# PEER query and expert-table stage: splitting the residual (lo) computation of streamed weight halves between VectorE and GpSimd

A Trainium2 kernel in raw Bass, reviewed for correctness before it was run.

## The reference

~~~python
import math
import jax, jax.numpy as jnp
from jax import lax
import numpy as np
D_MODEL = 2048
BATCH = 1
SEQ = 512
DEPTH = 1
DEC_BATCH = 8
DEC_SEQ = 8
PAST_LEN = 1024
PAGE_SIZE = 128
HEAD_DIM = 128
POOL_WINDOWS = (2, 4, 8, 16)
POOL_GROUPS = len(POOL_WINDOWS)
POOL_GROUP_WIDTH = D_MODEL // 16
POOL_WIDTH = POOL_GROUPS * POOL_GROUP_WIDTH
POOL_STATE = max(POOL_WINDOWS) - 1
FOX_HEADS = D_MODEL // 256
FOX_WIDTH = FOX_HEADS * HEAD_DIM
MEM_HEADS = 4
MEM_WIDTH = MEM_HEADS * HEAD_DIM
N_MEM = 256
N_BRANCH = 3
IN_COLS = POOL_WIDTH + 3 * FOX_WIDTH + FOX_HEADS + MEM_WIDTH + N_BRANCH * D_MODEL
Q_BLOCK = 128
FORGET_BIAS = 3.0
PEER_HEADS = 8
PEER_N_KEYS = 128
PEER_N_EXPERTS = PEER_N_KEYS * PEER_N_KEYS
PEER_KEY_DIM = 256
PEER_HALF = PEER_KEY_DIM // 2
PEER_TOPK = 16
PEER_BLOCK = 128
RMS_EPS = 1e-6
kernel_name = "pool_fox_mem_peer_hybrid_step"
F32 = jnp.float32
def rms_norm(x, g):
    xf = x.astype(F32)
    y = xf * lax.rsqrt(jnp.mean(xf * xf, axis=-1, keepdims=True) + RMS_EPS)
    return (y * g.astype(F32)).astype(x.dtype)
def split_in(z, b_f):
    B, T, _ = z.shape
    o = 0
    u_pool = z[..., o:o + POOL_WIDTH]; o += POOL_WIDTH
    q = z[..., o:o + FOX_WIDTH].reshape(B, T, FOX_HEADS, HEAD_DIM); o += FOX_WIDTH
    k = z[..., o:o + FOX_WIDTH].reshape(B, T, FOX_HEADS, HEAD_DIM); o += FOX_WIDTH
    v = z[..., o:o + FOX_WIDTH].reshape(B, T, FOX_HEADS, HEAD_DIM); o += FOX_WIDTH
    f_logit = z[..., o:o + FOX_HEADS]; o += FOX_HEADS
    q_mem = z[..., o:o + MEM_WIDTH].reshape(B, T, MEM_HEADS, HEAD_DIM); o += MEM_WIDTH
    gates = z[..., o:].reshape(B, T, N_BRANCH, D_MODEL)
    logf = jax.nn.log_sigmoid(f_logit.astype(F32) + b_f.astype(F32))
    return u_pool, q, k, v, logf, q_mem, gates
def pool_mix(u_full, n_prefix, pos0, pool_w, pool_scale):
    B, L, _ = u_full.shape
    T = L - n_prefix
    uf = u_full.astype(F32).reshape(B, L, POOL_GROUPS, POOL_GROUP_WIDTH)
    cs = jnp.concatenate([jnp.zeros_like(uf[:, :1]), jnp.cumsum(uf, axis=1)], axis=1)
    r = n_prefix + jnp.arange(T)
    pos = pos0 + jnp.arange(T)
    win = jnp.array(POOL_WINDOWS, jnp.int32)
    lo = jnp.maximum(r[:, None] + 1 - win[None, :], 0)
    cnt = jnp.minimum(pos[:, None] + 1, win[None, :]).astype(F32)
    gidx = jnp.arange(POOL_GROUPS)[None, :]
    win_sum = cs[:, r + 1] - cs[:, lo, gidx]
    pooled = win_sum / cnt[None, :, :, None] - uf[:, n_prefix:]
    y = jnp.einsum('btgc,gcd->btgd', pooled.astype(u_full.dtype), pool_w)
    y = y * pool_scale.reshape(POOL_GROUPS, POOL_GROUP_WIDTH)
    return y.reshape(B, T, POOL_WIDTH)
def fox_prompt(q, k, v, logf):
    B, S, H, Dh = q.shape
    scale = Dh ** -0.5
    c = jnp.cumsum(logf, axis=1)
    c_k = c.transpose(0, 2, 1)
    nb = S // Q_BLOCK
    qb = q.reshape(B, nb, Q_BLOCK, H, Dh).transpose(1, 0, 2, 3, 4)
    cb = c.reshape(B, nb, Q_BLOCK, H).transpose(1, 0, 3, 2)
    kpos = jnp.arange(S)
    def block(args):
        qi, ci, i = args
        s = jnp.einsum('bqhd,bkhd->bhqk', qi, k, preferred_element_type=F32) * scale
        s = s + ci[..., None] - c_k[:, :, None, :]
        qpos = i * Q_BLOCK + jnp.arange(Q_BLOCK)
        s = jnp.where(kpos[None, :] <= qpos[:, None], s, -jnp.inf)
        p = jax.nn.softmax(s, axis=-1).astype(v.dtype)
        return jnp.einsum('bhqk,bkhd->bqhd', p, v)
    o = lax.map(block, (qb, cb, jnp.arange(nb)))
    return o.transpose(1, 0, 2, 3, 4).reshape(B, S, H * Dh)
def fox_sample(q, k_new, v_new, logf_new, k_past, v_past, logf_past):
    B, T, H, Dh = q.shape
    P = k_past.shape[1]
    scale = Dh ** -0.5
    c = jnp.cumsum(jnp.concatenate([logf_past.astype(F32), logf_new], axis=1), axis=1)
    bias = c[:, P:].transpose(0, 2, 1)[..., None] - c.transpose(0, 2, 1)[:, :, None, :]
    s_past = jnp.einsum('bqhd,bkhd->bhqk', q, k_past, preferred_element_type=F32)
    s_new = jnp.einsum('bqhd,bkhd->bhqk', q, k_new, preferred_element_type=F32)
    s = jnp.concatenate([s_past, s_new], axis=-1) * scale + bias
    causal = jnp.arange(T)[None, :] <= jnp.arange(T)[:, None]
    mask = jnp.concatenate([jnp.ones((T, P), bool), causal], axis=1)
    s = jnp.where(mask, s, -jnp.inf)
    p = jax.nn.softmax(s, axis=-1).astype(v_new.dtype)
    o = (jnp.einsum('bhqk,bkhd->bqhd', p[..., :P], v_past)
         + jnp.einsum('bhqk,bkhd->bqhd', p[..., P:], v_new))
    return o.reshape(B, T, H * Dh)
def mem_kv(mem, g, w_k, w_v):
    B, M, _ = mem.shape
    mn = rms_norm(mem, g)
    mk = (mn @ w_k).reshape(B, M, MEM_HEADS, HEAD_DIM)
    mv = (mn @ w_v).reshape(B, M, MEM_HEADS, HEAD_DIM)
    return mk, mv
def mem_attend(q, mk, mv):
    B, T, H, Dh = q.shape
    s = jnp.einsum('bqhd,bmhd->bhqm', q, mk, preferred_element_type=F32) * (Dh ** -0.5)
    p = jax.nn.softmax(s, axis=-1).astype(mv.dtype)
    return jnp.einsum('bhqm,bmhd->bqhd', p, mv).reshape(B, T, H * Dh)
def merge(b_pool, b_fox, b_mem, gates, w_up_pool, w_up_fox, w_up_mem, w_out):
    g = jax.nn.sigmoid(gates.astype(F32)).astype(b_pool.dtype)
    m = (g[..., 0, :] * (b_pool @ w_up_pool)
         + g[..., 1, :] * (b_fox @ w_up_fox)
         + g[..., 2, :] * (b_mem @ w_up_mem))
    return m @ w_out
def peer_ffn(h, w_q, subkeys, u, v):
    B, T, D = h.shape
    n = B * T
    xt = h.reshape(n, D)
    q = (xt @ w_q).reshape(n, PEER_HEADS, 2, PEER_HALF)
    s = jnp.einsum('nhpd,hpkd->nhpk', q, subkeys, preferred_element_type=F32)
    s_top, i_top = lax.top_k(s, PEER_TOPK)
    cand = s_top[:, :, 0, :, None] + s_top[:, :, 1, None, :]
    cand_idx = i_top[:, :, 0, :, None] * PEER_N_KEYS + i_top[:, :, 1, None, :]
    best, sel = lax.top_k(cand.reshape(n, PEER_HEADS, PEER_TOPK * PEER_TOPK), PEER_TOPK)
    eidx = jnp.take_along_axis(cand_idx.reshape(n, PEER_HEADS, -1), sel, axis=-1)
    gate = jax.nn.softmax(best, axis=-1).astype(h.dtype)
    E = PEER_HEADS * PEER_TOPK
    eidx = eidx.reshape(n, E)
    gate = gate.reshape(n, E)
    pad = (-n) % PEER_BLOCK
    xp = jnp.pad(xt, ((0, pad), (0, 0)))
    ip = jnp.pad(eidx, ((0, pad), (0, 0)))
    gp = jnp.pad(gate, ((0, pad), (0, 0)))
    nb = (n + pad) // PEER_BLOCK
    def block(args):
        xb, ib, gb = args
        a = jax.nn.gelu(jnp.einsum('ted,td->te', u[ib], xb), approximate=False)
        return jnp.einsum('te,ted->td', gb * a, v[ib])
    out = lax.map(block, (xp.reshape(nb, PEER_BLOCK, D), ip.reshape(nb, PEER_BLOCK, E),
                          gp.reshape(nb, PEER_BLOCK, E)))
    return out.reshape(nb * PEER_BLOCK, D)[:n].reshape(B, T, D)
def setup_inputs(seed: int = 0) -> dict:
    key = jax.random.key(seed)
    ks = jax.random.split(key, 32)
    nrm = lambda k, shape, s=1.0: jax.random.normal(k, shape, F32) * s
    n_pages = PAST_LEN // PAGE_SIZE
    n_used = DEC_BATCH * n_pages
    n_phys = (5 * n_used + 3) // 4
    page_table = jax.random.permutation(ks[0], n_phys)[:n_used].reshape(DEC_BATCH, n_pages).astype(jnp.int32)
    D = D_MODEL
    return {
        "x_prompt": nrm(ks[1], (BATCH, SEQ, D)),
        "x_sample": nrm(ks[2], (DEC_BATCH, DEC_SEQ, D)),
        "cache_k": nrm(ks[3], (DEPTH, n_phys, PAGE_SIZE, FOX_HEADS, HEAD_DIM)),
        "cache_v": nrm(ks[4], (DEPTH, n_phys, PAGE_SIZE, FOX_HEADS, HEAD_DIM)),
        "cache_logf": jax.nn.log_sigmoid(FORGET_BIAS + nrm(ks[5], (DEPTH, n_phys, PAGE_SIZE, FOX_HEADS))),
        "state_pool": nrm(ks[6], (DEPTH, DEC_BATCH, POOL_STATE, POOL_WIDTH)),
        "cache_mem_k": nrm(ks[7], (DEPTH, DEC_BATCH, N_MEM, MEM_HEADS, HEAD_DIM)),
        "cache_mem_v": nrm(ks[8], (DEPTH, DEC_BATCH, N_MEM, MEM_HEADS, HEAD_DIM)),
        "page_table": page_table,
        "mem_prompt": nrm(ks[9], (BATCH, N_MEM, D)),
        "norm_mix_g": 1.0 + nrm(ks[10], (DEPTH, D), 0.1),
        "w_in": nrm(ks[11], (DEPTH, D, IN_COLS), D ** -0.5),
        "b_f": FORGET_BIAS + nrm(ks[12], (DEPTH, FOX_HEADS), 0.1),
        "pool_w": nrm(ks[13], (DEPTH, POOL_GROUPS, POOL_GROUP_WIDTH, POOL_GROUP_WIDTH), POOL_GROUP_WIDTH ** -0.5),
        "pool_scale": 1.0 + nrm(ks[14], (DEPTH, POOL_WIDTH), 0.1),
        "mem_norm_g": 1.0 + nrm(ks[15], (DEPTH, D), 0.1),
        "w_mem_k": nrm(ks[16], (DEPTH, D, MEM_WIDTH), D ** -0.5),
        "w_mem_v": nrm(ks[17], (DEPTH, D, MEM_WIDTH), D ** -0.5),
        "w_up_pool": nrm(ks[18], (DEPTH, POOL_WIDTH, D), POOL_WIDTH ** -0.5),
        "w_up_fox": nrm(ks[19], (DEPTH, FOX_WIDTH, D), FOX_WIDTH ** -0.5),
        "w_up_mem": nrm(ks[20], (DEPTH, MEM_WIDTH, D), MEM_WIDTH ** -0.5),
        "w_out": nrm(ks[21], (DEPTH, D, D), D ** -0.5),
        "norm_ffn_g": 1.0 + nrm(ks[22], (DEPTH, D), 0.1),
        "w_peer_q": nrm(ks[23], (DEPTH, D, PEER_HEADS * PEER_KEY_DIM), D ** -0.5),
        "peer_subkeys": nrm(ks[24], (DEPTH, PEER_HEADS, 2, PEER_N_KEYS, PEER_HALF), PEER_HALF ** -0.5),
        "peer_u": nrm(ks[25], (DEPTH, PEER_N_EXPERTS, D), D ** -0.5),
        "peer_v": nrm(ks[26], (DEPTH, PEER_N_EXPERTS, D), PEER_HEADS ** -0.5),
        "norm_final_g": 1.0 + nrm(ks[27], (D,), 0.1),
    }
def reference(x_prompt, x_sample, cache_k, cache_v, cache_logf, state_pool, cache_mem_k, cache_mem_v,
              page_table, mem_prompt, norm_mix_g, w_in, b_f, pool_w, pool_scale, mem_norm_g, w_mem_k,
              w_mem_v, w_up_pool, w_up_fox, w_up_mem, w_out, norm_ffn_g, w_peer_q, peer_subkeys,
              peer_u, peer_v, norm_final_g):
    xp = x_prompt
    kp_l, vp_l, fp_l, pp_l, mkp_l, mvp_l = [], [], [], [], [], []
    for layer in range(DEPTH):
        xn = rms_norm(xp, norm_mix_g[layer])
        u_pool, q, k, v, logf, q_mem, gates = split_in(xn @ w_in[layer], b_f[layer])
        b_pool = pool_mix(u_pool, 0, 0, pool_w[layer], pool_scale[layer])
        b_fox = fox_prompt(q, k, v, logf)
        mk, mv = mem_kv(mem_prompt, mem_norm_g[layer], w_mem_k[layer], w_mem_v[layer])
        b_mem = mem_attend(q_mem, mk, mv)
        xp = xp + merge(b_pool, b_fox, b_mem, gates, w_up_pool[layer], w_up_fox[layer],
                        w_up_mem[layer], w_out[layer])
        xp = xp + peer_ffn(rms_norm(xp, norm_ffn_g[layer]), w_peer_q[layer], peer_subkeys[layer],
                           peer_u[layer], peer_v[layer])
        kp_l.append(k); vp_l.append(v); fp_l.append(logf)
        pp_l.append(u_pool[:, -POOL_STATE:]); mkp_l.append(mk); mvp_l.append(mv)
    y_prompt = rms_norm(xp, norm_final_g)
    xs = x_sample
    DB = xs.shape[0]
    ks_l, vs_l, fs_l, ps_l = [], [], [], []
    for layer in range(DEPTH):
        xn = rms_norm(xs, norm_mix_g[layer])
        u_pool, q, k, v, logf, q_mem, gates = split_in(xn @ w_in[layer], b_f[layer])
        pool_full = jnp.concatenate([state_pool[layer].astype(u_pool.dtype), u_pool], axis=1)
        b_pool = pool_mix(pool_full, POOL_STATE, PAST_LEN, pool_w[layer], pool_scale[layer])
        k_past = cache_k[layer][page_table].reshape(DB, -1, FOX_HEADS, HEAD_DIM)
        v_past = cache_v[layer][page_table].reshape(DB, -1, FOX_HEADS, HEAD_DIM)
        f_past = cache_logf[layer][page_table].reshape(DB, -1, FOX_HEADS)
        b_fox = fox_sample(q, k, v, logf, k_past, v_past, f_past)
        b_mem = mem_attend(q_mem, cache_mem_k[layer], cache_mem_v[layer])
        xs = xs + merge(b_pool, b_fox, b_mem, gates, w_up_pool[layer], w_up_fox[layer],
                        w_up_mem[layer], w_out[layer])
        xs = xs + peer_ffn(rms_norm(xs, norm_ffn_g[layer]), w_peer_q[layer], peer_subkeys[layer],
                           peer_u[layer], peer_v[layer])
        ks_l.append(k); vs_l.append(v); fs_l.append(logf); ps_l.append(pool_full[:, -POOL_STATE:])
    y_sample = rms_norm(xs, norm_final_g)
    k_prompt = jnp.stack(kp_l); v_prompt = jnp.stack(vp_l); logf_prompt = jnp.stack(fp_l)
    pool_prompt = jnp.stack(pp_l); mem_k_prompt = jnp.stack(mkp_l); mem_v_prompt = jnp.stack(mvp_l)
    k_sample = jnp.stack(ks_l); v_sample = jnp.stack(vs_l); logf_sample = jnp.stack(fs_l)
    pool_sample = jnp.stack(ps_l)
    return (y_prompt, y_sample, k_prompt, v_prompt, logf_prompt, pool_prompt, mem_k_prompt, mem_v_prompt,
            k_sample, v_sample, logf_sample, pool_sample)
_drawn_inputs = setup_inputs
def setup_inputs(seed=0):
    import zlib
    import numpy as np
    out = dict(_drawn_inputs(seed))
    spreads = {}
    factors = {}
    for name, (base, spread) in spreads.items():
        noise = np.random.default_rng([zlib.crc32(name.encode()), seed]).standard_normal(out[name].shape)
        drawn = base * np.exp(spread * noise) if base else spread * noise
        out[name] = __import__('jax').numpy.asarray(drawn.astype(out[name].dtype))
    for name, factor in factors.items():
        out[name] = (out[name] * factor).astype(out[name].dtype)
    return out
~~~

## The kernel before

This version passed the check below.

Parts that the change does not touch are left out, as marked.

~~~python
import numpy as np
from contextlib import ExitStack
import concourse.bass as bass
from concourse import mybir
F32, F32R, I32, U32 = mybir.dt.float32, mybir.dt.float32r, mybir.dt.int32, mybir.dt.uint32
ACT, ALU, AX = mybir.ActivationFunctionType, mybir.AluOpType, mybir.AxisListType
D = 2048
P = 128
KC = D // P
T_P, T_S = 512, 64
T = T_P + T_S
DB, DT = 8, 8
FOX, MEM, HD = 8, 4, 128
N_MEM = 256
PAGES, PAGE = 8, 128
N_PHYS = 80
WINDOWS = (2, 4, 8, 16)
STATE = 15
SCALE = float(HD) ** -0.5
EPS = 1e-6
NEG = -1e30
PH, PK, PTOP, NKEY = 8, 16, 16, 128
NEXP = PH * PTOP
N_EXPERTS = NKEY * NKEY
NTILE = N_EXPERTS // P
GRP = 8
TB, TPB = T - P, T_P - P
ND = TB - P
NB = 4
COLS, ROWS = [ND, 0, P, 2 * P], [P, P, P, ND - 2 * P]
X_ROWS, X_AT = [128, 128, 128, 64, 128], [0, 128, 256, 384, 448]
Q0, QM0, K0, V0, U0, F0, NZ = 0, 8, 12, 20, 28, 32, 33
NGATE = 3 * KC
EARLY = NZ - U0
RING_K, RING_V = 6, 5
BASE = 16512
O_IDENT, O_SMALL, O_MKT, O_MVTOK, O_GB, O_ATT, O_Z, O_R1 = 0, 512, 1536, 5632, 9728, 17920, 27168, 103200
O_X1 = O_ATT
O_CAUS, O_LF, O_CP, O_CS, O_CNT = O_ATT, O_ATT + 512, O_ATT + 2816, O_ATT + 4864, O_ATT + 8992
O_R2, O_W = O_R1 + KC * T * 4, O_R1 + 2 * KC * T * 4
O_R1T, O_R2T, O_ZT = O_R1 + KC * TB * 4, O_R2 + KC * TB * 4, O_Z + NZ * TB * 4
def build(nc, a):
# ... lines 43 to 46 left out
    def sem(name):
        live.append(nc.alloc_semaphore(name=name))
# ... lines 49 to 53 left out
    with ctx:
        gates_dram = nc.dram_tensor("gates_scratch", [NGATE, P, TB], F32, kind="Internal").ap()
        acts_dram = nc.dram_tensor("activations_scratch", [NTILE, P, ND], F32, kind="Internal").ap()
        x1_dram = nc.dram_tensor("x1_scratch", [TB, D], F32, kind="Internal").ap()
        mem_dram = nc.dram_tensor("mem_scratch", [P, 2048], F32, kind="Internal").ap()
        route_dram = nc.dram_tensor("routes_scratch", [N_EXPERTS * ND, 1], F32, kind="Internal").ap()
# ... lines 60 to 73 left out
        acc = ctx.enter_context(nc.psum_tensor("acc", [P, 2, 2, 512], F32))
        tps = ctx.enter_context(nc.psum_tensor("tps", [P, 4, 512], F32))
# ... lines 76 to 200 left out
        A_STRIPES = ([("w_z", s) for s in (*range(U0, NZ), *range(U0))] + [("w_gate", g) for g in range(NGATE)]
                     + [("w_up", n) for n in range(KC)] + [("w_out", n) for n in range(KC)] + [("w_pq", n) for n in range(KC)])
        NA, GATE_A, UP_A, OUT_A, Q_A = len(A_STRIPES), NZ, NZ + NGATE, NZ + NGATE + KC, NZ + NGATE + 2 * KC
# ... lines 204 to 228 left out
        NM, NX = 2 * MEM, 5
        with nc.Block() as block:
# ... lines 231 to 286 left out
            def _(dve):
# ... lines 288 to 298 left out
                def lo_out():
                    for g in range(4):
                        dve.wait_ge(s_xh, g + 1)
                        nc.vector.tensor_tensor(xf_lo[:, 4 * g:4 * g + 4, :], tps[:, g, :].rearrange("p (c t) -> p c t", c=4),
                                                xf_hi[:, 4 * g:4 * g + 4, :].bitcast(F32), ALU.subtract).then_inc(s_xlo, 1)
                def copy_out(b):
                    n, c0 = X_ROWS[b], X_AT[b] - P
# ... lines 306 to 329 left out
            def _(pe):
# ... lines 331 to 344 left out
                for n in range(NM):
                    for h in range(2):
                        pe.wait_ge(q["lo"], 2 * n + h + 1)
                        if h == 0 and n >= 2:
                            pe.wait_ge(q["act"], n - 1)
# ... lines 350 to 401 left out
        TOP_AT = place[0]
# ... lines 403 to 419 left out
        NPAIR, ZPAIR = (UP_A + 1) // 2, (GATE_A + 1) // 2
        HALF_PAIRS = 2 * NPAIR
        STEP_AT = {2 * ZPAIR + 3 + 3 * p: p for p in range(NU0 + 2)}
# ... lines 423 to 455 left out
        with nc.Block() as block:
            @block.sync
            def _(sp):
# ... lines 459 to 462 left out
                for k in (2, 3, 0, 1):
                    sp.wait_ge(s_used, max(j for j in range(2 * NA) if j % 8 == k) + 1)
                    sp.dma_start(raw[:, k, :], half_rows("w_z", 2 * U0 + k)).then_inc(q1["loaded"][k], 16)
            @block.gpsimd
            def _(pool):
                pool.dma_start(cnt_inv[:], a["cnt_inv"]).then_inc(s_pc, 16)
                pool.dma_start(pool_w_f[:], a["pool_w"]).then_inc(s_pc, 16)
                nc.gpsimd.memset(ones_f[:], 1.0).then_inc(s_ini, 1)
                pool.dma_start(neg_first[:], a["negsel_p"]).then_inc(s_ac, 16)
                pool.dma_start(causal[:], a["causal"]).then_inc(s_ac, 16)
# ... lines 473 to 475 left out
                pool.dma_start(a["z_out"][:, U0 - K0:F0 - K0, 0:P], z_first[:, U0:F0, :]).then_inc(s_zo, 16)
                nc.gpsimd.tensor_copy(u_tail[:], z_first[:, U0:F0, P - 16:P]).then_inc(s_ut, 1)
                pool.wait_ge(s_zf, ZPAIR)
                pool.dma_start(a["z_out"][:, 0:FOX, 0:P], k_first[:]).then_inc(s_zo, 16)
# ... lines 480 to 487 left out
            def _(act):
                def drain(g):
                    act.wait_ge(s_used, min(4 * g + 4, 2 * UP_A))
                    src = rows_of(g)
                    if g < ZPAIR and g >= 2:
# ... lines 493 to 588 left out
            def _(dve):
# ... lines 590 to 604 left out
                def less_self(g):
# ... lines 606 to 611 left out
                    nc.vector.scalar_tensor_tensor(out=pooled[:, 16:P], in0=src[:, 32:PW0], scalar=1.0 / w, in1=u[:, 16:P],
                                                   op0=ALU.mult, op1=ALU.subtract).then_inc(s_pd, 1)
                def scaled(g):
                    dve.wait_ge(s_ym, g + 1)
# ... lines 616 to 619 left out
                def lower():
                    dve.wait_ge(s_fa, 1)
                    nc.vector.tensor_scalar(lf1[:], lf1[:], 0.0, None, ALU.min).then_inc(s_fv, 1)
                def summed():
                    dve.wait_ge(s_fa, 3)
                    dve.wait_ge(s_fv, 2)
                    nc.vector.tensor_tensor(logf[:, 0:P], lf1[:], lf2[:], ALU.subtract).then_inc(s_fv, 1)
                    dve.wait_ge(s_fv, 3)
                    dve.wait_ge(s_ini, 1)
# ... lines 629 to 861 left out
        X_PARTS = [(0, 1), (1, 2), (2, 4), (4, 8), (8, 12), (12, 16)]
        s_xsh, s_xsl = sem("x_hi_ready"), sem("x_split")
        z = at("z", [P, NZ, TB], F32, O_Z)
        O_TMP = O_Z + 15 * TB * 4
        place = [O_TMP]
        PW, SW = 16 + TPB, 24
# ... lines 868 to 898 left out
        JOBS_Z, JOBS_M, JOBS_O = 152, 20, 36
# ... lines 900 to 917 left out
        def gather_first(pool, r, s_row_, s_used_, k, wait):
# ... lines 919 to 921 left out
            pool.indirect_dma_start(ring_f[k][:], None, a[table], bass.IndirectOffsetOnAxis(ap=eidx_first[:, e:e + 1], axis=0)).then_inc(s_row_[k], 16)
        def take_v_row(dve, r, s_row_, s_used_, n, slot):
            e = r - NEXP
            dve.wait_ge(s_row_, n)
# ... lines 926 to 929 left out
        CHOICE = {(0, 1): ["list7"], (1, 0): ["candidates", "choose0"], (1, 1): ["choose1", "choose2"], (2, 0): ["choose3", "choose4"],
                  (2, 1): ["choose5", "choose6"], (3, 0): ["choose7", "shift"], (3, 1): ["unpack"], (4, 0): ["look_up0"], (4, 1): ["look_up1"],
                  (5, 0): ["number", "weigh"]}
        ROWS_FROM = 9
# ... lines 934 to 936 left out
        with nc.Block() as block:
# ... lines 938 to 943 left out
            def _(pool):
                pool.dma_start(iota_f[:], a["iota16"]).then_inc(s_con, 16)
                pool.dma_start(st_buf[:], a["state_pool"]).then_inc(s_st, 16)
                pool.dma_start(pool_w[:], a["pool_w"]).then_inc(s_pc, 16)
                nc.gpsimd.memset(ones8[:], 1.0).then_inc(s_init, 1)
                nc.gpsimd.memset(zero[:], 0.0).then_inc(s_z0, 1)
                by_sample = a["page_table"].rearrange("o (b j) -> b (o j)", b=DB)
                for b in range(DB):
# ... lines 952 to 957 left out
                pool.wait_ge(s_pgl, 16 * (DB + 1))
                nc.gpsimd.tensor_scalar(pages[:], pages[:], float(FOX), head_row[:, 0:1], ALU.mult, ALU.add).then_inc(s_pgi, 1)
                pool.wait_ge(s_pgi, 1)
                for j in range(PAGES):
# ... lines 962 to 981 left out
                for r in range(3, JOBS_Z):
# ... lines 983 to 988 left out
                    if r == NEXP + 2:
                        pool.wait_ge(s_rused, NEXP)
                        nc.gpsimd.memset(n2_p[:], 0.0).then_inc(s_n0, 1)
                        pool.dma_start(pt[:], a["page_table"]).then_inc(s_nl, 16)
                        pool.dma_start(negsel_s[:], a["negsel_s"]).then_inc(s_nl, 16)
# ... lines 994 to 1005 left out
            def _(act):
# ... lines 1007 to 1036 left out
                GELU_AT = min((n, h) for n in range(NS1) for h in range(2) if rows_by(n, h) >= NEXP)
# ... lines 1038 to 1053 left out
            def _(dve):
# ... lines 1055 to 1077 left out
                def less_self(g):
# ... lines 1079 to 1084 left out
                    nc.vector.scalar_tensor_tensor(out=pooled[:, TPB:TB].rearrange("p (b t) -> p b t", b=DB),
                                                   in0=src[:, PW:].rearrange("p (b c) -> p b c", b=DB)[:, :, 16:SW],
                                                   scalar=1.0 / w, in1=u[:, TPB:TB].rearrange("p (b t) -> p b t", b=DB),
                                                   op0=ALU.mult, op1=ALU.subtract).then_inc(s_pd, 1)
                def scaled(g):
                    dve.wait_ge(s_ym, g + 1)
# ... lines 1091 to 1097 left out
                def lower():
                    dve.wait_ge(s_fa, 1)
                    nc.vector.tensor_scalar(lt1[:], lt1[:], 0.0, None, ALU.min).then_inc(s_fv, 1)
                def sigmoid_log():
                    dve.wait_ge(s_fa, 3)
                    dve.wait_ge(s_fv, 2)
                    nc.vector.tensor_tensor(logf[:, P:T], lt1[:], lt2[:], ALU.subtract).then_inc(s_fv, 1)
                def summed():
                    dve.wait_ge(s_fv, 3)
# ... lines 1107 to 1119 left out
                def shift():
                    nc.vector.tensor_tensor(ebest_f[:], best_f[:], best_f[:, :, 0:1].to_broadcast([P, PH, PTOP]), ALU.subtract).then_inc(s_eb, 1)
                def unpack():
                    dve.wait_ge(s_con, 16)
# ... lines 1124 to 1167 left out
                def x_low(k):
                    c0, c1 = X_PARTS[k]
                    dve.wait_ge(s_xsh, k + 1)
                    nc.vector.tensor_tensor(x_lo[:, c0:c1, :], x_t[:, c0:c1, :], x_hi[:, c0:c1, :].bitcast(F32), ALU.subtract).then_inc(s_xsl, 1)
                between = {
                    (5, 0): [lambda: padded(0), lambda: windows(0, 2)], (5, 1): [lambda: less_self(0), biased],
# ... lines 1174 to 1192 left out
            def _(pe):
# ... lines 1194 to 1197 left out
                def one(i, s):
                    for h in range(2):
                        pe.wait_ge(q1["lo"], 4 * i + 2 * s + h + 1)
                        if h == 0 and not (isinstance(i, int) and 2 * i + s < 2):
                            pe.wait_ge(q1["act"], 2 * i + s - 1)
# ... lines 1203 to 1221 left out
        O_K = O_R2 + 4 * FOX * HD * 4
# ... lines 1223 to 1232 left out
        with nc.Block() as block:
# ... lines 1234 to 1241 left out
            def _(pool):
                nc.gpsimd.memset(ones[:], 1.0).then_inc(s_ones, 1)
            @block.scalar
            def _(act):
# ... lines 1246 to 1284 left out
        O_V = O_Z + V0 * TB * 4 + RING_V * 4096
# ... lines 1286 to 1288 left out
        PAIRS, QUADS = DB // 2, DB // 4
# ... lines 1290 to 1292 left out
        NP, NS = len(units["p"]), len(units["s"])
# ... lines 1294 to 1301 left out
        STEPS = 39
# ... lines 1303 to 1331 left out
        S = {c: {x: sem(f"att_{w}_{x}") for x in ("logits", "max", "negmax", "exps", "recips", "probs", "weighted", "drained")}
# ... lines 1333 to 1351 left out
        with nc.Block() as block:
# ... lines 1353 to 1360 left out
            def _(pool):
                def place_q(u):
# ... lines 1363 to 1368 left out
                    last.then_inc(s_qz, 1)
                nc.gpsimd.memset(qz[:], 0.0).then_inc(s_qc, 1)
                nc.gpsimd.memset(qzm[:], 0.0).then_inc(s_qc, 1)
                nc.gpsimd.memset(pt_s[:, :, P:], 0.0).then_inc(s_qc, 1)
                pool.wait_ge(s_qc, 2)
                place_q(0)
# ... lines 1375 to 1496 left out
            def _(pe):
# ... lines 1498 to 1527 left out
                QUAD_HEADS = [4 * g + r for r in range(4) for g in range(2)]
# ... lines 1529 to 1669 left out
        O_T = O_X1 + NB * D * 4
# ... lines 1671 to 1687 left out
        with nc.Block() as block:
            @block.sync
            def _(sp):
                for j in range(2 * KC):
                    load_half(sp, q3, j, half_rows("w_up", j))
                for j in range(4):
                    sp.wait_ge(q3["mm"], 2 * KC - 3 + j)
                    sp.dma_start(raw[:, j, :], half_rows("w_out", j)).then_inc(q4["loaded"][j], 16)
                for j in range(4, 2 * KC):
                    load_half(sp, q4, j, half_rows("w_out", j))
# ... lines 1698 to 1762 left out
            def _(dve):
                def branches(g):
                    dve.wait_ge(s_bh, g + 1)
                    nc.vector.tensor_tensor(bt_lo[:, 4 * g:4 * g + 4, :], b_t[:, 4 * g:4 * g + 4, :],
                                            bt_hi[:, 4 * g:4 * g + 4, :].bitcast(F32), ALU.subtract).then_inc(s_bl, 1)
                link = linker(dve, s_mch)
                def products(n):
# ... lines 1770 to 1780 left out
                def merge_lo(n):
                    dve.wait_ge(s_mh, n + 1)
                    nc.vector.tensor_tensor(m_lo[:, n, :], merged[:], m_hi[:, n, :].bitcast(F32), ALU.subtract).then_inc(s_ml, 1)
                def added(n):
                    if n == 0:
# ... lines 1786 to 1821 left out
            def _(pe):
                for n in range(KC):
# ... lines 1824 to 1827 left out
                    for h in range(2):
                        pe.wait_ge(q3["lo"], 2 * n + h + 1)
                        if h == 0 and n >= 2:
                            pe.wait_ge(s_mp, n - 1)
# ... lines 1832 to 1840 left out
                for n in range(KC):
                    for h in range(2):
                        pe.wait_ge(q4["lo"], 2 * n + h + 1)
                        if h == 0 and n >= 2:
                            pe.wait_ge(q4["act"], n - 1)
# ... lines 1846 to 1861 left out
        q6 = stream_sems("peer")
        def slot(j):
            k = j % 4
            return wide_hi[k // 2][:, k % 2, :], wide_lo[k // 2][:, k % 2, :]
        def split_hi(act, i, s, q):
            for h in range(2):
                j = 2 * s + h
                act.wait_ge(q["loaded"][j % 4], 16 * (i + j // 4 + 1))
                act.wait_ge(q["mm"], 4 * i + j + 1)
                nc.scalar.activation(slot(j)[0], raw[:, j % 4, :], ACT.Copy).then_inc(q["hi"], 1)
        def split_lo(dve, i, s, q):
            for h in range(2):
                j = 2 * s + h
                dve.wait_ge(q["hi"], 4 * i + j + 1)
                hi, lo = slot(j)
                nc.vector.tensor_tensor(lo, raw[:, j % 4, :], hi.bitcast(F32), ALU.subtract).then_inc(q["lo"], 1)
        def multiply_table(par, h, cn, q, before=None):
            for c in range(8):
# ... lines 1880 to 1885 left out
            last.then_inc(q["mm"], 1)
        def first_halves(sp, name, q, behind=None, halves=0):
            for n in range(4):
                j = (halves + n) % 4
                if behind:
                    sp.wait_ge(behind["lo"], halves - 3 + n)
                sp.dma_start(raw[:, j, :], half_rows(name, j)).then_inc(q["loaded"][j], 16)
        NQ = 2 * PH
        NCAND = 80
        NS_ = NQ + NTILE
        NGAT, NSCT = NEXP, 3 * NEXP
        JOBS_U = NEXP * 2 - JOBS_Z - JOBS_M - JOBS_O
# ... lines 1898 to 1903 left out
        SUMS = 4
# ... lines 1905 to 1924 left out
        steps_a = then("first_list_steps", [P, NB, PTOP], F32)
        sel = then("sel", [P, NB, PTOP], U32)
        eid_f = then("eid_f", [P, NB, PTOP], F32)
        cand = then("cand", [P, NB, NCAND], F32)
        assert place[0] <= O_T
        place = [O_T + 8192]
        rest_l = then("rest_of_lists", [P, 2, 2, NKEY], F32)
        rest_c = then("rest_of_candidates", [P, 2, NCAND], F32)
        onehot = then("onehot", [P, NB, PTOP, PTOP], F32)
        same = then("same_expert", [P, 3, PTOP, 3 * PTOP], F32)
        sk = then("sk", [P, 2, 2, NKEY], F32)
        a_out = then("a_out", [P, 2, ND], F32)
        dots = then("dots", [P, NGAT], F32)
        assert place[0] <= O_ZT
        rows_at = [O_R1T, O_R2T, O_GB, O_T, O_ZT]
        NROW = len(rows_at)
        ring = [at(f"ring{k}", [P, D], F32, o) for k, o in enumerate(rows_at)]
        q7 = stream_sems("peerv")
        s_con = sem("peer_constants")
        s_nm, s_nrt, s_nr, s_nd = (sem(f"ffn_norm_{x}") for x in ("mean", "root", "rstd", "diagonal"))
        s_nt, s_nhi, s_nlo = (sem(f"ffn_norm_{x}") for x in ("chunk_turned", "chunk_hi", "chunk_lo"))
        s_skl = [sem(f"subkeys_loaded{k}") for k in range(2)]
        s_sco, s_cop, s_lst, s_tk = (sem(f"topk_{x}") for x in ("scores", "scores_copied", "lists_done", "chain"))
        s_eb, s_ex, s_head = (sem(f"topk_{x}") for x in ("best_shifted", "exps", "head_done"))
        s_hr, s_wts, s_geld = sem("h_row_ready"), sem("first_weights_ready"), sem("gates_applied")
        s_st = [sem(f"activations_stored{k}") for k in range(2)]
        s_gat = [sem(f"row_gathered{k}") for k in range(NROW)]
        s_used, s_sct, s_gel = sem("row_used"), sem("gates_scattered"), sem("gelu_done")
        GROUP = 14
        U_IN = GROUP - 2
        def stripe(s):
            g, r = divmod(s, GROUP)
            if g < PH:
                return ("q", 2 * g + r) if r < 2 else ("u", U_IN * g + r - 2)
            return "u", s - NQ
        HEAD_STEPS = {4: ("list0",), 5: ("list1",), 6: ("list2",), 7: ("list3",), 8: ("candidates", "choose0"),
                      9: ("choose1",), 10: ("choose2", "choose3"), 11: ("shift",), 12: ("unpack",), 13: ("look_up0",), 14: ("look_up1",),
                      15: ("number", "weigh"), 16: ("sums0", "sums1"), 17: ("sums2",)}
        FIRST_STEPS = {4: ("list0", "list1"), 5: ("list2", "list3"), 6: ("candidates",), 7: ("choose0", "choose1"),
                       8: ("choose2", "choose3"), 9: ("shift",), 10: ("unpack", "look_up0"), 11: ("look_up1", "number"), 12: ("weigh",)}
        plan = {}
        for h in range(PH):
            for r, names in (HEAD_STEPS if h else FIRST_STEPS).items():
                for name in names:
                    plan.setdefault(GROUP * h + r, []).append((h, name))
        exp_at = {s + 1: h for s in plan for h, name in plan[s] if name == "shift"}
        LAST_FREE = GROUP * (PH - 1) + 19
        V_FIRST = min(JOBS_U, 15)
        def u_rows_by(s):
            if s < 18:
                return max(0, s - 14) // 2
            return min(NGAT, 8 * (min(s, LAST_FREE) - 18) // 7 + 2 + max(0, s - LAST_FREE))
        def v_rows_by(s):
            if s < 14:
                return min(V_FIRST, V_FIRST * (s + 1) // 14)
            return min(JOBS_U, V_FIRST + max(0, s - LAST_FREE) * (JOBS_U - V_FIRST + 1) // (NS_ - 1 - LAST_FREE))
        order = []
        taken_by = {}
        for s in range(NS_):
            for kind, by in (("u", u_rows_by), ("v", v_rows_by)):
                n0 = sum(k == kind for k, _ in order)
                order += [(kind, n) for n in range(n0, by(s))]
            taken_by[s] = len(order)
        order += [("u", n) for n in range(u_rows_by(NS_ - 1), NGAT)] + [("v", n) for n in range(v_rows_by(NS_ - 1), JOBS_U)]
        NROWS = len(order)
        LAST_U = max(n for n, (kind, _) in enumerate(order) if kind == "u")
        def scatters_before(q):
            return min(NSCT, 3 * sum(kind == "u" for kind, _ in order[:q]))
        with nc.Block() as block:
            @block.sync
            def _(sp):
                def subkeys(h):
                    sp.dma_start(sk[:, h % 2], a["subkeys"][:, 2 * h:2 * h + 2, :]).then_inc(s_skl[h % 2], 16)
                def half(j, k):
                    kind, n = stripe(j // 2)
                    row = (2 * n + j % 2) * P
                    sp.dma_start(raw[:, k, :], a["w_pq" if kind == "q" else "w_peer_u"][row:row + P, :]).then_inc(q6["loaded"][k], 16)
                first_halves(sp, "w_pq", q6)
                subkeys(0)
                subkeys(1)
                sp.dma_start(iota[:], a["iota16"]).then_inc(s_con, 16)
                sp.dma_start(tok[:], a["token"]).then_inc(s_con, 16)
                for j in range(4, 2 * GROUP * PH):
                    h, r = divmod(j, 2 * GROUP)
                    if r == 0 and h >= 2:
                        sp.wait_ge(s_sco, 2 * (h - 1))
                        subkeys(h)
                    sp.wait_ge(q6["lo"], j - 3)
                    half(j, j % 4)
                w = a["w_peer_u"]
                with sp.Fori(U_IN * PH // 2, NTILE // 2) as i:
                    for k in range(4):
                        sp.wait_ge(q6["lo"], 4 * i + k + 2 * NQ - 3)
                        sp.dma_start(raw[:, k, :], w[bass.ds((4 * i + k) * P, P), :]).then_inc(q6["loaded"][k], 16)
                first_halves(sp, "w_peer_v", q7, behind=q6, halves=2 * NS_)
            @block.gpsimd
            def _(pool):
                def scatter(x):
                    h, n, b = x // 48, x // 3, 1 + x % 3
                    if x % 48 == 0:
                        pool.wait_ge(s_head, h + 1)
                        if x:
                            pool.wait_ge(s_sct, 16 * x)
                    pool.indirect_dma_start(route_dram, bass.IndirectOffsetOnAxis(ap=route[0:ROWS[b], b, n:n + 1], axis=0),
                                            gsum[0:ROWS[b], h % SUMS, b - 1, n % PTOP:n % PTOP + 1], None).then_inc(s_sct, 16)
                def gather(q):
                    kind, n = order[q]
                    if q >= NROW:
                        pool.wait_ge(s_used, q - NROW + 1)
                    elif q == 2:
                        pool.wait_ge(s_hr, 1)
                    elif q == 3:
                        pool.wait_ge(s_nlo, KC)
                    if kind == "u" and n % PTOP == 0:
                        pool.wait_ge(s_head, n // PTOP + 1)
                    e = JOBS_Z + JOBS_M + JOBS_O - NEXP + n
                    table, at_ = ("peer_u", eidx[:, 0, n:n + 1]) if kind == "u" else ("peer_v", eidx_first[:, e:e + 1])
                    pool.indirect_dma_start(ring[q % NROW][:], None, a[table], bass.IndirectOffsetOnAxis(ap=at_, axis=0)).then_inc(s_gat[q % NROW], 16)
                for b in range(NB):
                    pool.dma_start(x1_dram[COLS[b]:COLS[b] + ROWS[b], :], x1[0:ROWS[b], b, :]).then_inc(s_park, 16)
                x = 0
                for q in range(NROWS):
                    while x < scatters_before(q):
                        scatter(x)
                        x += 1
                    gather(q)
                while x < NSCT:
                    scatter(x)
                    x += 1
                pool.wait_ge(s_sct, 16 * NSCT)
            @block.scalar
            def _(act):
                def drain_q(s, n):
                    h = n // 2
                    act.wait_ge(q6["mm"], 2 * s + 6)
                    if h:
                        act.wait_ge(s_sco, 2 * h)
                    nc.scalar.activation(qp[:, n % 2, :], acc[:, s % 2, 0, 0:TB], ACT.Copy).then_inc(q6["act"], 1)
                def drain_u(s, tile):
                    par = tile % 2
                    act.wait_ge(q6["mm"], 2 * s + 6)
                    if tile >= 2:
                        act.wait_ge(s_st[par], 16 * (tile // 2))
                    nc.scalar.activation(a_out[:, par, :], acc[:, s % 2, 0, 0:ND], ACT.Gelu).then_inc(q6["act"], 1)
                    act.wait_ge(q6["act"], s + 3)
                    act.dma_start(acts_dram[tile], a_out[:, par, :]).then_inc(s_st[par], 16)
                def copy_scores(h):
                    if h == 0:
                        act.wait_ge(s_hr, 1)
                        act.wait_ge(s_park, 16 * NB)
                    else:
                        act.wait_ge(s_lst, NB * h)
                    for g in range(2):
                        act.wait_ge(s_sco, 2 * h + g + 1)
# ... lines 2079 to 2109 left out
            def _(dve):
# ... lines 2111 to 2122 left out
                def shift():
                    nc.vector.tensor_tensor(ebest[:], best[:], best[:, :, 0:1].to_broadcast([P, NB, PTOP]), ALU.subtract).then_inc(s_eb, 1)
                def unpack(h):
                    dve.wait_ge(s_lst, NB * (h + 1))
# ... lines 2127 to 2194 left out
                def row(q):
                    kind, n = order[q]
                    k = q % NROW
                    dve.wait_ge(s_gat[k], 16 * (q // NROW + 1))
                    if kind == "u":
                        nc.vector.scalar_tensor_tensor(out=ring[k][:], in0=ring[k][:], scalar=1.0, in1=hrow,
                                                       op0=ALU.mult, op1=ALU.mult, accum_out=dots[:, n:n + 1]).then_inc(s_used, 1)
                        return
                    e = JOBS_Z + JOBS_M + JOBS_O - NEXP + n
                    if q:
                        dve.wait_ge(s_used, q)
                    nc.vector.scalar_tensor_tensor(out=x1_first[:], in0=ring[k][:], scalar=dots_first[:, e:e + 1], in1=x1_first[:],
                                                   op0=ALU.mult, op1=ALU.add).then_inc(s_used, 1)
                def chunk_lo(c):
                    dve.wait_ge(s_nhi, c + 1)
                    nc.vector.scalar_tensor_tensor(out=h_lo[:, c, :], in0=tps[:, c % 4, 0:TB], scalar=g_col[:, c:c + 1], in1=h_hi[:, c, :].bitcast(F32),
                                                   op0=ALU.mult, op1=ALU.subtract).then_inc(s_nlo, 1)
                link(nc.vector.reduce_sum(ss2[:, 0:NB], ss_part[:], AX.X))
                nc.vector.tensor_scalar(ms2[:, 0:NB], ss2[:, 0:NB], 1.0 / D, EPS, ALU.mult, ALU.add).then_inc(s_nm, 1)
                dve.wait_ge(s_nrt, 1)
                nc.vector.reciprocal(rstd2[:, 0:NB], ms2[:, 0:NB]).then_inc(s_nr, 1)
                dve.wait_ge(s_nr, 1)
                for b in range(NB):
                    nc.vector.tensor_scalar(diag[:, b, :], ident[:], rstd2[:, b:b + 1], None, ALU.mult).then_inc(s_nd, 1)
                split_lo(dve, 0, 0, q6)
                for c in range(KC):
                    chunk_lo(c)
                for s in range(NS_):
                    if s:
                        split_lo(dve, s // 2, s % 2, q6)
                    if s == 1:
                        dve.wait_ge(s_nlo, KC)
                        nc.vector.scalar_tensor_tensor(out=hrow, in0=x1[:, 0, :], scalar=rstd2[:, 0:1], in1=g_row[:],
                                                       op0=ALU.mult, op1=ALU.mult).then_inc(s_hr, 1)
                        dve.wait_ge(s_hr, 1)
                        dve.wait_ge(s_con, 32)
                        nc.vector.memset(first[:, 0:1], 0.0)
                        nc.vector.tensor_scalar(first[:, 1:8], iota[:, 1:8], 8.0, 8.0, ALU.mult, ALU.add)
                        link(nc.vector.tensor_scalar(first[:, 8:16], iota[:, 8:16], 64.0, None, ALU.add))
                    q0 = taken_by[s - 1] if s else 0
                    early = q0 + (taken_by[s] - q0) // 2
                    for q in range(q0, early):
                        row(q)
                    for h, name in plan.get(s, ()):
                        step(h, name)
                    for q in range(early, taken_by[s]):
                        row(q)
                for q in range(taken_by[NS_ - 1], NROWS):
                    row(q)
                dve.wait_ge(s_gel, 1)
                nc.vector.tensor_tensor(wts[:], dots[:], gate[:, 0, :], ALU.mult)
            @block.tensor
            def _(pe):
                def one(s):
                    for h in range(2):
                        pe.wait_ge(q6["lo"], 2 * s + h + 1)
                        if h == 0:
                            pe.wait_ge(q6["act"], s + 1)
                        multiply_table(s % 2, h, TB if stripe(s)[0] == "q" else ND, q6)
                def scores(h):
                    pe.wait_ge(q6["act"], GROUP * h + 4)
                    pe.wait_ge(s_skl[h % 2], 16 * (h // 2 + 1))
                    if h:
                        pe.wait_ge(s_cop, 2 * h)
                    for b in range(NB):
                        for p in range(2):
                            c0 = b % 2 * 256 + p * NKEY
                            last = nc.tensor.matmul(acc[:, b // 2, 1, c0:c0 + NKEY], qp[:, p, COLS[b]:COLS[b] + P], sk[:, h % 2, p, :],
                                                    start=True, stop=True)
                        if b % 2:
                            last.then_inc(s_sco, 1)
                def turn_chunk(c):
                    if c >= 4:
# ... lines 2268 to 2274 left out
                def first_stripe(h, cc):
                    if cc == 8 * h:
                        pe.wait_ge(q6["lo"], h + 1)
                    turn_chunk(cc + 2) if cc + 2 < KC else None
                    pe.wait_ge(s_nlo, cc + 1)
# ... lines 2280 to 2285 left out
                for g in range(PH):
# ... lines 2287 to 2291 left out
                    with pe.Fori(GROUP // 2 * g + 2, GROUP // 2 * (g + 1)) as i:
                        for s in range(2):
                            for h in range(2):
                                pe.wait_ge(q6["lo"], 4 * i + 2 * s + h + 1)
                                if h == 0:
                                    pe.wait_ge(q6["act"], 2 * i + s + 1)
                                multiply_table(s, h, ND, q6)
                with pe.Fori(GROUP // 2 * PH, NS_ // 2) as i:
                    for s in range(2):
                        for h in range(2):
                            pe.wait_ge(q6["lo"], 4 * i + 2 * s + h + 1)
                            if h == 0:
                                pe.wait_ge(q6["act"], 2 * i + s + 1)
                            multiply_table(s, h, ND, q6)
        recycle(keep=q7["loaded"])
# ... lines 2307 to 2309 left out
        NG = NTILE // GRP
# ... lines 2311 to 2314 left out
        O_AG = O_T + KC * ND * 4
# ... lines 2316 to 2328 left out
        with nc.Block() as block:
            @block.sync
            def _(sp):
# ... lines 2332 to 2342 left out
                def tile_of(i, k):
                    sp.wait_ge(s_hm, 2 * i + k + GRP - 1)
                    load_tile(2 * i + k + GRP, k)
                def halves(i, k):
                    sp.wait_ge(q7["lo"], 4 * i + k - 3)
                    sp.dma_start(raw[:, k, :], w[bass.ds((4 * i + k) * P, P), :]).then_inc(q7["loaded"][k], 16)
                load_tile(GRP, 0)
                load_tile(GRP + 1, 1)
# ... lines 2351 to 2361 left out
            def _(pool):
                pool.sem_inc(s_used, 2)
                pool.sem_inc(s_hl, 2)
                def product(tile, par, loads):
                    pool.wait_ge(s_ag[par], 32 * loads)
                    pool.wait_ge(s_hl, tile + 1)
                    nc.gpsimd.tensor_tensor(hf[:, par, :], ag[:, par, 0, :], ag[:, par, 1, :], ALU.mult).then_inc(s_hm, 1)
                for t_ in range(0, GRP, 2):
                    pool.wait_ge(s_first[t_ // 2], 32)
                    nc.gpsimd.tensor_tensor(out_t[:, t_, :], out_t[:, t_, :], out_t[:, GRP + t_, :], ALU.mult).then_inc(s_he, 1)
                pool.wait_ge(s_hd, GRP // 2)
                pool.wait_ge(s_he, GRP // 2)
                pool.sem_inc(s_hm, GRP)
                for k in (2, 3, 0, 1):
                    if k == 0:
                        pool.wait_ge(s_hl, 2 + GRP)
                    nc.gpsimd.memset(out_t[:, 4 * k:4 * k + 4, :], 0.0).then_inc(s_clr, 1)
                def rows(i, build):
                    for s in range(2):
# ... lines 2381 to 2383 left out
                        pool.wait_ge(s_used, n + 1)
                        nc.gpsimd.tensor_copy(stage_e[:, s, 0:1], eidx[:, 0, bass.ds(n, 1)]).then_inc(s_stg, 1)
                        pool.wait_ge(s_stg, n + 1)
                        pool.sem_inc(s_ptick, 1)
# ... lines 2388 to 2448 left out
            def _(dve):
                def rest(tile, par, dst, hi):
                    dve.wait_ge(s_hh, tile + 1)
                    nc.vector.tensor_tensor(dst, hf[:, par:par + 1, :], hi.bitcast(F32), ALU.subtract).then_inc(s_hl, 1)
                split_lo(dve, 0, 0, q7)
                def first_rest(t_):
                    dve.wait_ge(s_hh, t_ + 1)
                    nc.vector.tensor_tensor(t_lo[:, t_:t_ + 1, :], out_t[:, t_:t_ + 1, :], t_hi[:, t_:t_ + 1, :].bitcast(F32), ALU.subtract).then_inc(s_hl, 1)
                for t_ in range(1, GRP, 2):
                    dve.wait_ge(s_first[t_ // 2], 32)
# ... lines 2459 to 2490 left out
            def _(pe):
                pe.sem_inc(q7["mm"], 4)
                pe.sem_inc(q7["dve"], 4)
                def half(gg, par, j, s, h, as_they_come=False):
                    n = 2 * KC * gg + KC * par + 4 * j + 2 * s + h
                    pe.wait_ge(q7["lo"], n + 1)
                    pe.wait_ge(q7["dve"], n + 1)
                    if not as_they_come:
# ... lines 2499 to 2510 left out
                QUARTERS = ((0, 0), (0, 1), (1, 0), (1, 1))
# ... lines 2512 to 2532 left out
        FINAL = [(x1[:, 0, :], P, P + COLS[0])] + [(x1[0:ROWS[b], b, :], ROWS[b], P + COLS[b]) for b in (1, 2, 3)]
# ... lines 2534 to 2599 left out
_OUTS = {
# ... lines 2601 to 2629 left out
def kernel(**inputs):
# ... lines 2631 to 2668 left out
    for name, x in arrays.items():
        x = np.ascontiguousarray(x)
        given["in_" + name] = x
        a[name] = nc.dram_tensor("in_" + name, x.shape, mybir.dt.from_np(x.dtype), kind="ExternalInput").ap()
    for name, shape in _OUTS.items():
        a[name] = nc.dram_tensor("out_" + name, shape, F32, kind="ExternalOutput").ap()
# ... lines 2675 to 2691 left out
~~~

## The change

In the PEER stage VectorE computes the low part of every streamed weight half, as well as the top-k steps and the gathered-row products. The change gives GpSimd the second half of each odd stripe from 15 to 141. GpSimd reports each half on a new semaphore, and VectorE passes that report on into `q6["lo"]`, so SP and PE keep their old waits. `rows_ahead_of` fits the GpSimd work between the row gathers so that neither engine starves the other.

~~~diff
--- before.py
+++ after.py
@@ -1948,8 +1948,9 @@
         s_eb, s_ex, s_head = (sem(f"topk_{x}") for x in ("best_shifted", "exps", "head_done"))
         s_hr, s_wts, s_geld = sem("h_row_ready"), sem("first_weights_ready"), sem("gates_applied")
         s_st = [sem(f"activations_stored{k}") for k in range(2)]
         s_gat = [sem(f"row_gathered{k}") for k in range(NROW)]
+        s_plo = sem("second_rest_by_gpsimd")
         s_used, s_sct, s_gel = sem("row_used"), sem("gates_scattered"), sem("gelu_done")
         GROUP = 14
         U_IN = GROUP - 2
         def stripe(s):
@@ -1987,8 +1988,15 @@
             taken_by[s] = len(order)
         order += [("u", n) for n in range(u_rows_by(NS_ - 1), NGAT)] + [("v", n) for n in range(v_rows_by(NS_ - 1), JOBS_U)]
         NROWS = len(order)
         LAST_U = max(n for n, (kind, _) in enumerate(order) if kind == "u")
+        POOL_REST = [s for s in range(GROUP + 1, NS_ - 1, 2)]
+        def rows_ahead_of(s):
+            for q in range(min(NROWS, taken_by[s - 2] + NROW - 1)):
+                kind, n = order[q]
+                if kind == "u" and n % PTOP == 0 and GROUP * (n // PTOP) + 18 >= s:
+                    return q
+            return min(NROWS, taken_by[s - 2] + NROW - 1)
         def scatters_before(q):
             return min(NSCT, 3 * sum(kind == "u" for kind, _ in order[:q]))
         with nc.Block() as block:
             @block.sync
@@ -2041,14 +2049,25 @@
                     table, at_ = ("peer_u", eidx[:, 0, n:n + 1]) if kind == "u" else ("peer_v", eidx_first[:, e:e + 1])
                     pool.indirect_dma_start(ring[q % NROW][:], None, a[table], bass.IndirectOffsetOnAxis(ap=at_, axis=0)).then_inc(s_gat[q % NROW], 16)
                 for b in range(NB):
                     pool.dma_start(x1_dram[COLS[b]:COLS[b] + ROWS[b], :], x1[0:ROWS[b], b, :]).then_inc(s_park, 16)
+                def rest_half(n, s):
+                    pool.wait_ge(q6["hi"], 2 * s + 2)
+                    hi, lo = slot(2 * (s % 2) + 1)
+                    nc.gpsimd.tensor_tensor(lo, raw[:, (2 * s + 1) % 4, :], hi.bitcast(F32), ALU.subtract).then_inc(s_plo, 1)
                 x = 0
+                halves = 0
                 for q in range(NROWS):
+                    while halves < len(POOL_REST) and rows_ahead_of(POOL_REST[halves]) <= q:
+                        rest_half(halves, POOL_REST[halves])
+                        halves += 1
                     while x < scatters_before(q):
                         scatter(x)
                         x += 1
                     gather(q)
+                while halves < len(POOL_REST):
+                    rest_half(halves, POOL_REST[halves])
+                    halves += 1
                 while x < NSCT:
                     scatter(x)
                     x += 1
                 pool.wait_ge(s_sct, 16 * NSCT)
@@ -2219,9 +2238,13 @@
                 split_lo(dve, 0, 0, q6)
                 for c in range(KC):
                     chunk_lo(c)
                 for s in range(NS_):
-                    if s:
+                    if s in POOL_REST:
+                        j = 2 * (s % 2)
+                        dve.wait_ge(q6["hi"], 2 * s + 1)
+                        nc.vector.tensor_tensor(slot(j)[1], raw[:, j, :], slot(j)[0].bitcast(F32), ALU.subtract).then_inc(q6["lo"], 1)
+                    elif s:
                         split_lo(dve, s // 2, s % 2, q6)
                     if s == 1:
                         dve.wait_ge(s_nlo, KC)
                         nc.vector.scalar_tensor_tensor(out=hrow, in0=x1[:, 0, :], scalar=rstd2[:, 0:1], in1=g_row[:],
@@ -2236,8 +2259,11 @@
                     for q in range(q0, early):
                         row(q)
                     for h, name in plan.get(s, ()):
                         step(h, name)
+                    if s in POOL_REST:
+                        dve.wait_ge(s_plo, POOL_REST.index(s) + 1)
+                        dve.sem_inc(q6["lo"], 1)
                     for q in range(early, taken_by[s]):
                         row(q)
                 for q in range(taken_by[NS_ - 1], NROWS):
                     row(q)
~~~

## The check

The check is the build for the chip, then a run in the instruction-level simulator with its race detector on. The run must end, and the outputs must be finite and agree with the reference within bounds. The ways it can end:

A. it passes
B. a data race: two accesses to the same memory (SBUF, PSUM or DRAM) that nothing orders, a PSUM bank conflict among them
C. a semaphore race: a wait that different increments can meet, or an increment or clear that is not ordered with a wait and can change what the wait sees
D. deadlock or hang: instructions wait on each other for ever, whether the build finds the cycle, the simulator stops, or the run times out
E. NaN or inf turns up in an output or on the way
F. wrong values: finite, but they differ from the reference by more than the check allows
G. a read of memory that was never written or still holds another tile's data, or an access out of bounds
H. the build refuses the kernel: no space, an operand or instruction that the hardware rules do not allow, or a check of the builder such as low-precision accumulation
I. the chip stops the program with an error

## The review, before the run

**Indices.** `NS_` is 16 + 128 = 144, so `POOL_REST` is 15, 17, …, 141, which is 64 stripes. For odd s the GpSimd half is `slot(3)` and `raw[:, 3]`, and the VectorE half is `slot(2)` and `raw[:, 2]`. Both match `split_lo`. The waits `2*s+1` and `2*s+2` on `q6["hi"]` equal the old `4*i+j+1`. Counts are safe: 64 increments of `s_plo` meet waits 1 to 64, and `lo` still gains two per stripe.

**Buffers.**
- GpSimd reads `raw[:, 3]` after `hi`, and ACT raised `hi` only after `loaded`.
- GpSimd overwrites lo slot 3 after `hi`, and ACT raised `hi` only after `q["mm"]` showed PE had finished with the slot.
- The reload of `raw[:, 3]` waits for `lo >= 2s+2`, which is reached through `s_plo` and then VectorE. These paths are closed, provided that the `lo` counts mean what they say.

**Pool order and deadlock.**
- The last gather before `rest_half(s)` is at most row `taken_by[s-2]+3`, counting from zero, less one for the strict bound. It needs only rows VectorE consumes by stripe s-2.
- A gather that opens head h waits for `s_head`. For h≥1 the head's last step is in stripe 14h+17, and `rows_ahead_of` puts every half with s ≤ 14h+18 before that gather.
- For h=0, halves 15 and 17 precede gather 15, which VectorE needs late in stripe 16. `hi >= 36` needs `lo` only through stripe 15 or 16. Stripe 16 is even, so VectorE raises `lo` to 34 before that row.
- For h≥1, rows 16h and 16h+1 are taken in stripe 14h+18, after the last affected odd stripe, 14h+17.
- The second `lo` increment now comes after the plan steps of stripe s. Odd steps (list1, list3, choose1, shift, look_up0, number, weigh, sums2) depend on scores or exps from earlier stripes, and from h=4 `weigh` also waits on `s_sct` for the scatters up to head h-4, which GpSimd issues before that stripe's half, so no cycle appears. Part of ACT's order is not shown.

**Semaphore order on `q6["lo"]`.** This is the doubtful place. In an affected stripe VectorE issues

`nc.vector.tensor_tensor(slot(j)[1], ...).then_inc(q6["lo"], 1)`

and later

`dve.wait_ge(s_plo, POOL_REST.index(s) + 1)` / `dve.sem_inc(q6["lo"], 1)`.

The first increment fires when the datapath finishes. The second is a sequencer action. The Trainium skill page on PSUM says that the sequencer waits only for earlier instructions to be dispatched, so an increment on a sequencer instruction is no completion signal.

The wait on `s_plo` proves only that GpSimd finished half 2s+1. GpSimd waited for ACT's `hi`, never for VectorE's half 2s.

Stripe 15 shows it bare. `taken_by[14] == taken_by[15] == 15`, so there are no rows, and the plan has no step at 15. The two increments then have only the `s_plo` wait between them. Before the stripe `lo` is 30. If VectorE arrives late, GpSimd may already be done and `sem_inc` can make 31 while the subtraction into slot 2 is running. PE's wait for `lo >= 31` would then admit a matmul on an unfinished slot 2. SP's reload of `raw[:, 2]` waits for the same value.

So either increment can meet the wait for 31. A row in between does not help: the u branch of `row` has no wait on its own engine.

Elsewhere the code puts a self-wait before this kind of relay: `pool.wait_ge(s_he, GRP // 2)` before `pool.sem_inc(s_hm, GRP)`, and `pool.wait_ge(s_stg, n + 1)` before `pool.sem_inc(s_ptick, 1)`. Here `dve.wait_ge(q6["lo"], 2 * s + 1)` is missing. If the simulator treats a sequencer increment as ordered behind earlier VectorE completions, the version passes.

**Rest.** The subtraction is the same formula, elementwise in SBUF, with no PSUM operand, so numerics should hold. A GpSimd write to the lo dtype is a small build risk. One more semaphore is a small cost. Contention for the shared SBUF port affects only time.

Least trust: the unguarded `dve.sem_inc(q6["lo"], 1)`.

A 0.35, B 0.08, C 0.47, D 0.04, E 0.01, F 0.02, G 0.01, H 0.02, I 0.00

Forecast: C

## The result

The version failed with a semaphore race.

~~~text
SemaphoreRace: DVE (I-23161) increments semaphore 127:peer_lo_ready from 31 to 32 and is not ordered after SP (I-18751)'s wait for it >= 29, which can be met by DVE (I-23155) (incremented it to 29) and also by this update: on hardware the wait may pass after either.
~~~

## The repair

A later version passed the same check. Against the failing version:

~~~diff
--- before.py
+++ after.py
@@ -2256,18 +2256,19 @@
                         link(nc.vector.tensor_scalar(first[:, 8:16], iota[:, 8:16], 64.0, None, ALU.add))
                     q0 = taken_by[s - 1] if s else 0
                     early = q0 + (taken_by[s] - q0) // 2
                     for q in range(q0, early):
                         row(q)
                     for h, name in plan.get(s, ()):
                         step(h, name)
                     if s in POOL_REST:
                         dve.wait_ge(s_plo, POOL_REST.index(s) + 1)
+                        dve.wait_ge(q6["lo"], 2 * s + 1)
                         dve.sem_inc(q6["lo"], 1)
                     for q in range(early, taken_by[s]):
                         row(q)
                 for q in range(taken_by[NS_ - 1], NROWS):
                     row(q)
                 dve.wait_ge(s_gel, 1)
                 nc.vector.tensor_tensor(wts[:], dots[:], gate[:, 0, :], ALU.mult)
             @block.tensor
             def _(pe):
~~~

## Why

The fault is the pair of VectorE increments of `q6["lo"]` in a stripe of `POOL_REST` such as 15, with no wait on VectorE's own work between them. The first is attached to the subtraction, `nc.vector.tensor_tensor(slot(j)[1], ...).then_inc(q6["lo"], 1)`, and fires when that instruction completes. The second is the bare `dve.sem_inc(q6["lo"], 1)`. The change puts before it only `dve.wait_ge(s_plo, POOL_REST.index(s) + 1)`, which shows that GpSimd has finished and shows nothing about VectorE's latest subtractions.

The numbers place the message in stripe 15, the first affected one. Stripes 0 to 14 give `lo` 30 increments. Stripe 15's subtraction makes 31 and its `sem_inc` makes 32, which is the reported "from 31 to 32". The increment to 29 is half 28, the first half of stripe 14.

`taken_by` is 15 for stripes 13, 14 and 15, and the plan has no step in 14 or 15, so no row or step lies between. From half 28 the VectorE code runs:

1. the subtraction of half 28;
2. a wait for `hi` 30 and the subtraction of half 29;
3. a wait for `hi` 31 and the subtraction of half 30;
4. the wait on `s_plo` and the `sem_inc`.

That is six instructions after the first, which fits I-23155 and I-23161 if each counts as one number.

SP's wait for 29 is `sp.wait_ge(q6["lo"], j - 3)` at j = 32, ahead of the reload of `raw[:, 0]`. The `s_plo` path does not reach that far:

- GpSimd's half 31 waits for `hi` 32, and ACT's copy of half 31 needs that half loaded.
- SP issued that load after its wait for 28, at j = 31. SP's next wait is the one for 29.
- ACT's wait on `mm` also leads back only to the matmul of half 27, hence to `lo` 28. This takes `mm` to start with an offset of 4, as `drain_u`'s `2 * s + 6` implies.

So the `sem_inc` is ordered after `lo` 28 and no later. With the subtractions of halves 28, 29 and 30 still in flight, it could itself lift 28 to 29 and let SP through. The planned source is I-23155; the other is I-23161. The simulated run did reach 31 before 32, so the report concerns an order that nothing enforces.

The repair is one line, `dve.wait_ge(q6["lo"], 2 * s + 1)`, before the `sem_inc`. In stripe 15 it waits for 31. In the code shown only VectorE increments `lo`, and the `sem_inc` stands behind the wait, so 31 can come only from the completed subtractions up to half 30. The bare increment can then only make 32 and cannot stand in for an earlier one. `2 * s + 1` gives the same guarantee in all 64 stripes. No cycle is added, because the awaited subtraction is already issued and needs nothing later.

This cures the fault, since the missing completion order is now enforced. Every other line of the repair is context. `POOL_REST`, `rows_ahead_of`, `rest_half`, the GpSimd placement and `s_plo` are unchanged in the version that passed, so they are not the cause.

The evidence does not settle whether the detector would also have named PE's waits or later stripes, nor whether the failing version's values were wrong.

## On a chip

The fault could do harm on a chip, though no chip run is shown: an early `lo` count can let SP reload a `raw` half that VectorE is still reading, or let PE multiply a low part that is not yet written, and the outputs could then be wrong. This rests on the Trainium skill page on PSUM, which says a sequencer instruction waits only for earlier instructions to be dispatched, so its increment is no completion signal, and on the SP and PE waits in the code. It needs GpSimd to finish its half while VectorE lags, so it would depend on timing.

## The review in hindsight

The review was right in cause and letter. The deciding step was to ask what the wait before the bare increment proves: "The wait on `s_plo` proves only that GpSimd finished half 2s+1. GpSimd waited for ACT's `hi`, never for VectorE's half 2s." It chose stripe 15, where no row or step lies between, and named the missing line, `dve.wait_ge(q6["lo"], 2 * s + 1)`, which is the repair. The comparison with `pool.wait_ge(s_he, GRP // 2)` before `pool.sem_inc(s_hm, GRP)` supported it.

One flaw is real. "Before the stripe `lo` is 30" takes stripe 14's two subtractions as landed, and so the review looked only at waits for 31. `split_lo` waits on `hi` alone, so those two can also be in flight. Following GpSimd's `hi` 32 back through ACT's load wait to SP's `lo` wait at j = 31 gives only 28. That shows the wait for 29, the one reported, to be exposed as well.

## What to carry to other kernels

When a change replaces an increment attached to an engine instruction with a bare `sem_inc` that relays another engine's work, check that a wait or an explicit drain on the relaying engine first shows its own earlier increments of the same semaphore to be complete. Program order does not place a sequencer increment after the completion of earlier engine instructions. To find which waits are exposed, trace the relay's wait back to the highest value of the semaphore that it proves; the waits above that value and below the count the relay itself should make are the ones that the wrong increment may meet.
